# A change to a kernel

A Trainium2 kernel in Tile. Each change is traced through the code before it is run; then its result is given, and at the end why.

## The inputs

From the reference program:

~~~python
D_MODEL = 2048
BATCH = 1
SEQ = 256
DEPTH = 1
GRID_W = 64
CTX_LEN = 256
MLA_HEADS = 8
Q_LORA = 512
KV_LORA = 256
NOPE_DIM = 128
ROPE_DIM = 64
V_DIM = 128
QK_DIM = NOPE_DIM + ROPE_DIM
ROPE_THETA = 10000.0
Q_BLOCK = 128
CHUNK = 128
SGU_GROUPS = 8
SGU_WIDTH = 1024
SGU_GROUP_DIM = SGU_WIDTH // SGU_GROUPS
D_FF = ((8 * D_MODEL // 3 + 255) // 256) * 256
N_BRANCH = 2
N_MOD = 6
EPS = 1e-6
OFF_KVC = Q_LORA
OFF_U = OFF_KVC + KV_LORA + ROPE_DIM
OFF_V = OFF_U + SGU_WIDTH
OFF_GATE = OFF_V + SGU_WIDTH
IN_COLS = OFF_GATE + N_BRANCH * D_MODEL
kernel_name = "hybrid_mla_sgu_prefix_dit_block"
_first_inputs = setup_inputs
_narrow_inputs = setup_inputs
~~~

The reference program's inputs, by name, type and shape:

~~~text
x: float32 [1, 256, 2048]
c: float32 [1, 2048]
ctx: float32 [1, 256, 2048]
c_ctx: float32 [2048]
w_mod: float32 [1, 2048, 12288]
b_mod: float32 [1, 12288]
norm1_g: float32 [1, 2048]
w_in: float32 [1, 2048, 6976]
q_norm_g: float32 [1, 512]
kv_norm_g: float32 [1, 256]
w_uq: float32 [1, 512, 1536]
w_ukv: float32 [1, 256, 2048]
qk_norm_q: float32 [1, 192]
qk_norm_k: float32 [1, 192]
sgu_norm_g: float32 [1, 1024]
sgu_norm_b: float32 [1, 1024]
w_spatial: float32 [1, 8, 128, 128]
b_spatial: float32 [1, 8, 128]
w_br_attn: float32 [1, 1024, 2048]
w_br_sgu: float32 [1, 1024, 2048]
w_out: float32 [1, 2048, 2048]
norm2_g: float32 [1, 2048]
w_ffn_in: float32 [1, 2048, 11264]
w_ffn_out: float32 [1, 5632, 2048]
~~~

## The kernel

This version passes the check below.

~~~python
from contextlib import ExitStack
import numpy as np
import concourse.bass as bass
import concourse.tile as tile
from concourse import mybir
from concourse._compat import with_exitstack
F32 = mybir.dt.float32
F32R = mybir.dt.float32r
AF = mybir.ActivationFunctionType
ALU = mybir.AluOpType
P = 128
D = 2048
KT = D // P
SEQ = 256
CTX = 256
TOK = SEQ + CTX
GRID_W = 64
HEADS = 8
Q_LORA = 512
KV_LORA = 256
NOPE = 128
ROPE = 64
V_DIM = 128
QK_DIM = NOPE + ROPE
CHUNK = 128
GROUPS = 8
SGU_W = 1024
D_FF = 5632
FT = D_FF // P
EPS = 1e-6
OFF_KVC = Q_LORA
OFF_U = OFF_KVC + KV_LORA + ROPE
OFF_V = OFF_U + SGU_W
OFF_GATE = OFF_V + SGU_W
WCOLS = 2048
WHALF = 1024
WPART = 512
RAW_BUFS = 10
MOD2_NOW = ((2, 1), (3, 0), (3, 1))
MOD2_DUE = 7
PM_BUFS = 4
W_BUFS = 8
GATE_RATE = 2.2
ATT_RATE = 2.9
SGU_RATE = 0.0
MOD_RATE = 1.4
KGROUPS = [list(range(a, b)) for a, b in ((0, 2), (2, 4), (4, 6), (6, 8), (8, 12), (12, 16))]
KV_ENDS = [6, 8, 12, 16]
MOD1 = [[0], [1], [2, 3], [4, 5], [6, 7], [8, 9], [10, 11], [12, 13], [14, 15]]
ORDER = "MMCMCCCMCCCCCXMKCMCKCMCKMCCCMCCKCCACCCC"
X2_AT = 8
HOLD_AT = 0
NT_KV, NT_Q, NT_V, NT_U, NT_G = 3, 4, 8, 8, 32
NT_GE = 4
NT_IN = NT_Q + NT_V + NT_U + NT_GE
ATT_GATES = [2, 2, 2, 2, 0, 4, 0, 2]
UQ_GATES = [2, 2, 0, 0, 0, 0]
SGU_GATES = [4, 4]
RW_BMOD, RW_N2, RW_SG, RW_SB, RW_BSP = 0, 16, 20, 22, 24
PR_BMOD = 0
PR_N1 = 96
PR_N2 = PR_N1 + KT
PR_QN = PR_N2 + KT
PR_KVN = PR_QN + 4
PR_GQ = PR_KVN + 2
PR_GK = PR_GQ + 2
PR_END = PR_GK + 2
C_HALF = 2 * P + 2 * SEQ
C_ROW = C_HALF + 2
C_SEL = C_ROW + 4
C_QUAD = C_SEL + 2
CST_END = C_QUAD + P
def in_chunks():
    out = []
    for g, ks in enumerate(KGROUPS):
        c = max(1, (WCOLS // P) // len(ks))
        out += [(g, list(range(i, min(i + c, NT_IN)))) for i in range(0, NT_IN, c)]
    return out
def kv_groups():
    return [list(range(a, b)) for a, b in zip([0] + KV_ENDS, KV_ENDS)]
@with_exitstack
def block_kernel(
    ctx: ExitStack,
    tc: tile.TileContext,
    xT: bass.AP,
    cxT: bass.AP,
    cT: bass.AP,
    prm_d: bass.AP,
    cst_d: bass.AP,
    wmod1: bass.AP,
    wmod2: bass.AP,
    win: bass.AP,
    wkv: bass.AP,
    wgate: bass.AP,
    wuq: bass.AP,
    wuk: bass.AP,
    wuv: bass.AP,
    wsp: bass.AP,
    rows: bass.AP,
    xN: bass.AP,
    wbrs: bass.AP,
    wbra: bass.AP,
    wout: bass.AP,
    wffi: bass.AP,
    wffo: bass.AP,
    out: bass.AP,
):
    nc = tc.nc
    V = nc.vector
    S = nc.scalar
    cp = ctx.enter_context(tc.tile_pool(name="cp", bufs=1))
    wp = ctx.enter_context(tc.tile_pool(name="wp", bufs=W_BUFS))
    gp = ctx.enter_context(tc.tile_pool(name="gp", bufs=60))
    sp = ctx.enter_context(tc.tile_pool(name="sp", bufs=8))
    dp = ctx.enter_context(tc.tile_pool(name="dp", bufs=1, space=bass.MemoryType.DRAM))
    pm = ctx.enter_context(tc.tile_pool(name="pm", bufs=PM_BUFS, space=bass.MemoryType.PSUM))
    pa = ctx.enter_context(tc.tile_pool(name="pa", bufs=8 - PM_BUFS, space=bass.MemoryType.PSUM))
    cnt = [0]
    def uid():
        cnt[0] += 1
        return cnt[0]
    def slot(dt=F32):
        return gp.tile([P, 512], dt, tag="g", name=f"g{uid()}")
    def small(cols, name, bufs=8):
        return sp.tile([P, cols], F32, tag=name, name=f"{name}{uid()}", bufs=bufs)
    def mmbank():
        return pm.tile([P, 512], F32, tag="mm", name=f"mm{uid()}")
    def auxbank():
        return pa.tile([P, 512], F32, tag="aux", name=f"ax{uid()}")
    prm = cp.tile([P, PR_END], F32, name="prm")
    c_sb = cp.tile([P, KT, 2], F32, name="c_sb")
    cst = cp.tile([P, CST_END], F32, name="cst")
    nc.sync.dma_start(c_sb, cT)
    ones = cp.tile([P, P], F32, name="ones")
    V.memset(ones, 1.0)
    ident = cst[:, 0:P]
    perm = cst[:, P:2 * P]
    rcos = cst[:, 2 * P:2 * P + SEQ]
    rsin = cst[:, 2 * P + SEQ:2 * P + 2 * SEQ]
    quad = cst[:, C_QUAD:C_QUAD + P]
    sel2 = cst[:, C_SEL:C_SEL + 2]
    def load_act(src):
        out = []
        for p in range(KT // 2):
            t = slot()
            nc.sync.dma_start(t.rearrange("p (k t) -> p k t", k=2), src[p])
            out.append(t)
        return out
    xs = load_act(xT)
    nc.sync.dma_start(prm, prm_d)
    nc.sync.dma_start(cst, cst_d)
    def pcol(i):
        return prm[:, i:i + 1]
    silw = cp.tile([P, KT * 2 + 32], F32, name="silw")
    V.memset(silw[:, KT * 2:], 0.0)
    sil = silw[:, 0:KT * 2].rearrange("p (k a) -> p k a", a=2)
    S.activation(sil, c_sb, AF.Silu)
    point5 = cp.tile([P, 32], F32, name="point5")
    V.memset(point5, 0.5)
    unit = cp.tile([P, 64], F32, name="unit")
    V.memset(unit, 0.0)
    V.memset(unit[:, 32:33], 1.0)
    b1p = cp.tile([P, KT], F32, name="b1p")
    V.tensor_scalar_add(b1p, prm[:, PR_BMOD + KT:PR_BMOD + 2 * KT], 1.0)
    eps = cp.tile([P, 1], F32, name="eps")
    V.memset(eps, EPS)
    class W:
        def __init__(self, src, ncols, split=True):
            self.raw = []
            self.parts = []
            for s in range(0, ncols, WHALF):
                n = min(WHALF, ncols - s)
                raw = wp.tile([P, WHALF], F32, tag="raw", name=f"raw{uid()}", bufs=RAW_BUFS)
                nc.sync.dma_start(raw[:, :n], src[P * s:P * (s + n)].rearrange("(p f) -> p f", p=P))
                self.raw.append(raw)
                if split:
                    for q in range(0, n, WPART):
                        e = min(WPART, n - q)
                        hi = wp.tile([P, WPART], F32R, tag="whi", name=f"whi{uid()}")
                        lo = wp.tile([P, WPART], F32R, tag="wlo", name=f"wlo{uid()}")
                        S.activation(hi[:, :e], raw[:, q:q + e], AF.Copy)
                        V.tensor_tensor(out=lo[:, :e], in0=raw[:, q:q + e], in1=hi[:, :e].bitcast(F32),
                                        op=ALU.subtract)
                        self.parts.append((hi, lo))
        def cols(self, c0, n=P):
            hi, lo = self.parts[c0 // WPART]
            c0 %= WPART
            return hi[:, c0:c0 + n], lo[:, c0:c0 + n]
    def flat(ap, off, ncols):
        return ap[off:off + P * ncols]
    def mm(out, lhsT, rhs, start=True, stop=True):
        nc.tensor.matmul(out, lhsT, rhs, start=start, stop=stop)
    def mm3(out, a, b, start, stop):
        mm(out, a[0], b[0], start, False)
        mm(out, a[0], b[1], False, False)
        mm(out, a[1], b[0], False, stop)
    def mm_wide(ps, a, act, start, stop):
        if not stop:
            mm(ps, a[0], act, start, False)
            mm(ps[:, 0:256], a[1], act[:, 0:256], False, False)
        else:
            mm(ps[:, 0:256], a[1], act[:, 0:256], start, False)
            mm(ps, a[0], act, False, True)
    def mm_wides(pss, parts, act, start, stop):
        def whole():
            for ps, a in zip(pss, parts):
                mm(ps, a[0], act, start, stop)
        def first():
            for ps, a in zip(pss, parts):
                mm(ps[:, 0:256], a[1], act[:, 0:256], start and stop, False)
        for step in (first, whole) if stop else (whole, first):
            step()
    def row_bcast(i):
        t = slot()
        nc.sync.dma_start(t, rows[i:i + 1, :].to_broadcast([P, 512]))
        return t
    def split_to(dst_hi, dst_lo, src):
        S.activation(dst_hi, src, AF.Copy)
        V.tensor_tensor(out=dst_lo, in0=src, in1=dst_hi.bitcast(F32), op=ALU.subtract)
    def hilo(t):
        return t[:, 0:256], t[:, 256:512]
    def rsqrt(dst, var, n):
        pp = dst.shape[0]
        a = slot()[:pp, :n]
        b = slot()[:pp, :n]
        S.activation(a, var, AF.Sqrt)
        V.reciprocal(a, a)
        V.tensor_tensor(out=b, in0=var, in1=a, op=ALU.mult)
        V.scalar_tensor_tensor(out=b, in0=b, scalar=-0.5, in1=a, op0=ALU.mult, op1=ALU.mult)
        V.scalar_tensor_tensor(out=dst, in0=b, scalar=1.5, in1=a, op0=ALU.add, op1=ALU.mult)
    def rms_rstd(dst, ps, dim, n):
        v = slot()[:dst.shape[0], :n]
        V.tensor_scalar(out=v, in0=ps, scalar1=1.0 / dim, scalar2=EPS, op0=ALU.mult, op1=ALU.add)
        rsqrt(dst, v, n)
    rst = cp.tile([P, TOK], F32, name="rst")
    ssum = auxbank()
    def quads(ps, i, n, lhsT, rhs):
        q = 32 * (i % 4)
        mm(ps[q:q + 32], lhsT, rhs, i < 4, i >= n - 4)
    def stats(tiles, off):
        part = auxbank()
        for p in range(KT // 2):
            sq = slot()
            S.activation(sq, tiles[p], AF.Square)
            for k in range(2):
                quads(part[:, 0:256], 2 * p + k, KT, ones[:, 0:32], sq[:, k * 256:(k + 1) * 256])
        e = slot()
        S.activation(e[:, 0:256], part[:, 0:256], AF.Copy)
        mm(ssum[:, off:off + 256], quad, e[:, 0:256])
        rms_rstd(rst[:, off:off + 256], ssum[:, off:off + 256], D, 256)
    stats(xs, 0)
    hs = {}
    hc = {}
    late = []
    mod1_off = [0]
    def mod1_item(ks):
        n = len(ks)
        ps = auxbank()
        for s in range(2):
            w = W(flat(wmod1, mod1_off[0], KT * n * P), KT * n * P, split=False)
            mod1_off[0] += P * KT * n * P
            per = WHALF // (n * P)
            for k in range(KT):
                quads(ps[:, s * n * P:(s + 1) * n * P], k, KT, silw[:, 2 * k:2 * k + 32],
                      w.raw[k // per][:, k % per * n * P:(k % per + 1) * n * P])
        e = slot()
        S.activation(e[:, :2 * n * P], ps[:, :2 * n * P], AF.Copy)
        mp = auxbank()
        for i in range(2 * n):
            nc.tensor.transpose(mp[:, i * P:(i + 1) * P], e[:, i * P:(i + 1) * P], ident)
        m = small(8, "m1")
        V.tensor_reduce(out=m[:, 0:4 * n].rearrange("p (i s) -> p i s", s=2),
                        in_=mp[:, 0:2 * n * P].rearrange("p (i q s) -> p i s q", i=2 * n, q=4)[:, :, 0:2, :],
                        op=ALU.add, axis=mybir.AxisListType.X)
        def per_ch(c, i):
            return c[:, i + ks[0]:i + ks[0] + n].unsqueeze(2).to_broadcast([P, n, 2])
        def parts(t, i):
            return t[:, 2 * n * i:2 * n * (i + 1)].rearrange("p (j s) -> p j s", j=n)
        sh, sc = parts(m, 0), parts(m, 1)
        V.tensor_tensor(out=sh, in0=sh, in1=per_ch(prm, PR_BMOD), op=ALU.add)
        V.tensor_tensor(out=sc, in0=sc, in1=per_ch(b1p, 0), op=ALU.add)
        V.tensor_tensor(out=sc, in0=sc, in1=per_ch(prm, PR_N1), op=ALU.mult)
        def apply(tiles, store, s):
            hh = slot()[:, :n * 256]
            V.tensor_tensor(out=hh.rearrange("p (k t) -> p k t", k=n),
                            in0=tiles[ks[0] // 2][:, ks[0] % 2 * 256:ks[0] % 2 * 256 + n * 256].rearrange(
                                "p (k t) -> p k t", k=n),
                            in1=rst[:, s * 256:(s + 1) * 256].unsqueeze(1).to_broadcast([P, n, 256]),
                            op=ALU.mult)
            for jj, k in enumerate(ks):
                v = hh[:, jj * 256:(jj + 1) * 256]
                S.activation(v, v, AF.Identity, bias=m[:, 2 * jj + s:2 * jj + s + 1],
                             scale=m[:, 2 * n + 2 * jj + s:2 * n + 1 + 2 * jj + s])
                t = slot(F32R)
                split_to(t[:, 0:256], t[:, 256:512], v)
                store[k] = t
        apply(xs, hs, 0)
        late.append(lambda: apply(cxs, hc, 1))
        if cxs:
            late.pop()()
    sh2 = cp.tile([P, KT], F32, name="sh2")
    g1b, sc2b, g2b = [], [], []
    def mod2_items():
        due = []
        def shift(b):
            c0 = PR_BMOD + 3 * KT + b * 8
            V.tensor_tensor(out=sh2[:, b * 8:(b + 1) * 8], in0=sh2[:, b * 8:(b + 1) * 8], in1=prm[:, c0:c0 + 8],
                            op=ALU.add)
        def finish(s, b, h, t):
            bias = row_bcast(RW_BMOD + s * 4 + 2 * b + h)
            V.tensor_tensor(out=bias, in0=t, in1=bias, op=ALU.add)
            if s == 2:
                n2 = row_bcast(RW_N2 + 2 * b + h)
                V.scalar_tensor_tensor(out=bias, in0=bias, scalar=1.0, in1=n2, op0=ALU.add, op1=ALU.mult)
            (g1b if s == 0 else sc2b if s == 2 else g2b).append(bias)
        for s in (1, 0, 2, 3):
            for b in range(2):
                acc = wp.tile([P, WHALF], F32, tag="acc", name=f"acc{uid()}", bufs=1)
                for k in range(KT):
                    w = W(flat(wmod2, ((s * 2 + b) * KT + k) * P * WHALF, WHALF), WHALF, split=False)
                    if k == 0:
                        V.tensor_scalar_mul(acc, w.raw[0], sil[:, k, 0:1])
                    else:
                        V.scalar_tensor_tensor(out=acc, in0=w.raw[0], scalar=sil[:, k, 0:1], in1=acc,
                                               op0=ALU.mult, op1=ALU.add)
                    if k == MOD2_DUE:
                        for f in due:
                            f()
                        due.clear()
                    if k < KT - 1:
                        yield
                if (s, b) in MOD2_NOW:
                    for h in range(2):
                        ps = auxbank()
                        mm(ps, ones, acc[:, h * 512:(h + 1) * 512])
                        finish(s, b, h, ps)
                    yield
                    continue
                ps = auxbank()
                for q in range(4):
                    mm(ps[32 * q:32 * q + 32, 0:256], ones[:, 0:32], acc[:, 256 * q:256 * q + 256])
                e = slot()
                S.activation(e[:, 0:256], ps[:, 0:256], AF.Copy)
                m_d = dp.tile([4, 256], F32, name=f"m_d{uid()}")
                for q in range(4):
                    nc.gpsimd.dma_start(m_d[q:q + 1, :], e[32 * q:32 * q + 1, 0:256])
                if s == 1:
                    nc.gpsimd.dma_start(sh2[:, b * 8:(b + 1) * 8], m_d.rearrange("q (j p) -> p (q j)", p=P))
                    due.append(lambda b=b: shift(b))
                for h in range(2 if s != 1 else 0):
                    t = slot()
                    nc.gpsimd.dma_start(t.rearrange("p (q f) -> p q f", q=2),
                                        m_d[2 * h:2 * h + 2, :].unsqueeze(0).to_broadcast([P, 2, 256]))
                    due.append(lambda s=s, b=b, h=h, t=t: finish(s, b, h, t))
                yield
    bg = mod2_items()
    bg_state = [0.0, 0]
    def background(rate):
        bg_state[0] += rate
        while bg_state[0] >= 1.0:
            bg_state[0] -= 1.0
            if next(bg, 1) is None:
                bg_state[1] += 1
    def background_until(n):
        while bg_state[1] < n:
            if next(bg, 1) is not None:
                break
            bg_state[1] += 1
    def rotate(dst, t):
        ps = auxbank()
        mm(ps[:, 0:256], perm, t)
        u = slot()[:, 0:256]
        V.tensor_tensor(out=u, in0=ps[:, 0:256], in1=rsin, op=ALU.mult)
        V.tensor_tensor(out=dst, in0=t, in1=rcos, op=ALU.mult)
        V.tensor_tensor(out=dst, in0=dst, in1=u, op=ALU.add)
    qn, kvn = [], []
    kr_sq, krot = slot(), slot()
    def latents(acc_q, acc_kv):
        ps = auxbank()
        for i in range(2):
            sq = slot()
            S.activation(sq, acc_q[i], AF.Square)
            for k in range(2):
                mm(ps[:, 0:256], ones, sq[:, k * 256:(k + 1) * 256], i + k == 0, i + k == 2)
        rq0 = slot()
        rms_rstd(rq0[:, 0:256], ps[:, 0:256], Q_LORA, 256)
        for k in range(4):
            v = slot()[:, 0:256]
            V.scalar_tensor_tensor(out=v, in0=acc_q[k // 2][:, (k % 2) * 256:(k % 2 + 1) * 256],
                                   scalar=pcol(PR_QN + k), in1=rq0[:, 0:256], op0=ALU.mult, op1=ALU.mult)
            t = slot(F32R)
            split_to(t[:, 0:256], t[:, 256:512], v)
            qn.append(t)
        ps = auxbank()
        for k in range(2):
            sq = slot()
            S.activation(sq, acc_kv[k], AF.Square)
            mm(ps, ones, sq, k == 0, k == 1)
        rk0 = slot()
        rms_rstd(rk0, ps, KV_LORA, 512)
        for k in range(2):
            v = slot()
            V.scalar_tensor_tensor(out=v, in0=acc_kv[k], scalar=pcol(PR_KVN + k), in1=rk0,
                                   op0=ALU.mult, op1=ALU.mult)
            hi, lo = slot(F32R), slot(F32R)
            split_to(hi, lo, v)
            kvn.append((hi, lo))
        S.activation(kr_sq, acc_kv[2], AF.Square)
        kg = slot()
        V.tensor_scalar_mul(kg, acc_kv[2], pcol(PR_GK + 1))
        rotate(krot[:, 0:256], kg[:, 0:256])
        V.tensor_copy(krot[:, 256:512], kg[:, 256:512])
    acc = [slot() for _ in range(NT_IN // 2)]
    chunks = in_chunks()
    cxs = []
    ng = len(KGROUPS)
    done = [0]
    off = [0]
    def load_ctx():
        cxs.extend(load_act(cxT))
        stats(cxs, 256)
        for f in late:
            f()
        late.clear()
    pcur = {}
    def in_chunk(g, ts):
        ks = KGROUPS[g]
        nk = len(ks)
        n = len(ts) * nk * P
        w = W(flat(win, off[0], n), n)
        off[0] += P * n
        for ti, t in enumerate(ts):
            i, h = divmod(t, 2)
            if h == 0:
                pcur[i] = mmbank()
            ps = pcur[i]
            for ki, k in enumerate(ks):
                mm3(ps[:, h * 256:(h + 1) * 256], w.cols((ti * nk + ki) * P), hilo(hs[k]),
                    ki == 0, ki == nk - 1)
            if h == 1 and g == 0:
                S.activation(acc[i], ps, AF.Copy)
            elif h == 1:
                V.tensor_tensor(out=acc[i], in0=ps, in1=acc[i], op=ALU.add)
    acc_kv = [slot() for _ in range(NT_KV)]
    koff = [0]
    def kv_chunk(ks):
        nk = len(ks)
        w = W(flat(wkv, koff[0], NT_KV * nk * P), NT_KV * nk * P)
        koff[0] += P * NT_KV * nk * P
        for t in range(NT_KV):
            ps = mmbank()
            for src, o in ((hs, 0), (hc, 256)):
                for ki, k in enumerate(ks):
                    mm3(ps[:, o:o + 256], w.cols((t * nk + ki) * P), hilo(src[k]), ki == 0, ki == nk - 1)
            if ks[0] == 0:
                S.activation(acc_kv[t], ps, AF.Copy)
            else:
                V.tensor_tensor(out=acc_kv[t], in0=ps, in1=acc_kv[t], op=ALU.add)
    todo = {"M": [lambda ks=ks: mod1_item(ks) for ks in MOD1],
            "X": [load_ctx],
            "C": [lambda c=c: in_chunk(*c) for c in chunks],
            "K": [lambda ks=ks: kv_chunk(ks) for ks in kv_groups()],
            "A": [lambda: latents(acc[0:2], acc_kv)]}
    for o in ORDER:
        todo[o].pop(0)()
    acc_v = [acc[2 + i] for i in range(4)]
    acc_u = [acc[6 + i] for i in range(4)]
    gate_a, gate_b = acc[(NT_IN - NT_GE) // 2:], []
    sgo = []
    raw_gates = list(gate_a)
    def sigmoids():
        for d in raw_gates:
            S.activation(d, d, AF.Sigmoid)
        raw_gates.clear()
    def fill_items():
        for i in range((NT_G - NT_GE) // 2):
            d = slot()
            pair = [mmbank(), mmbank()]
            for c in range(2):
                w = W(flat(wgate, (2 * i + c) * P * WCOLS, WCOLS), WCOLS)
                for kk in range(KT // 2):
                    k = c * (KT // 2) + kk
                    mm_wides(pair, [w.cols((2 * kk + h) * P) for h in range(2)], hs[k], k == 0, k == KT - 1)
                if c == 0:
                    yield
            for h, ps in enumerate(pair):
                v = d[:, h * 256:(h + 1) * 256]
                S.activation(v, ps[:, 256:512], AF.Copy)
                V.tensor_tensor(out=v, in0=ps[:, 0:256], in1=v, op=ALU.add)
            raw_gates.append(d)
            (gate_b if i < NT_G // 4 else gate_a).append(d)
            yield
        sigmoids()
        for i in range(8):
            w = W(flat(wbrs, i * P * WCOLS, WCOLS), WCOLS)
            ps = mmbank()
            for j in range(2):
                for k in range(8):
                    mm3(ps[:, j * 256:(j + 1) * 256], w.cols((j * 8 + k) * P), hilo(sgo[k]), k == 0, k == 7)
            V.tensor_tensor(out=gate_b[i], in0=ps, in1=gate_b[i], op=ALU.mult)
            yield
    gi = fill_items()
    def fill(n, rate):
        for _ in range(n):
            if next(gi, 1) is None:
                background(rate)
    sw = [slot() for _ in range(2)]
    for i in range(2):
        nc.sync.dma_start(sw[i], wsp[i])
    sb = [row_bcast(RW_BSP + i) for i in range(2)]
    sg = [row_bcast(RW_SG + i) for i in range(4)]
    for i in range(4):
        S.activation(acc_v[i], acc_v[i], AF.Gelu)
    for i in range(4):
        gelu = S.activation(acc_u[i], acc_u[i], AF.Gelu)
    fill(SGU_GATES[0], SGU_RATE)
    vn = []
    for n in range(2):
        st = small(12, "bst")
        nat = []
        for half in range(2):
            ps = auxbank()
            for i in range(4):
                j = half * 4 + i
                nc.tensor.transpose(ps[:, i * P:(i + 1) * P],
                                    acc_v[j // 2][:, (j % 2) * 256 + n * P:(j % 2) * 256 + (n + 1) * P], ident)
            d = slot()
            S.activation(d, ps, AF.Copy)
            V.bn_stats(out=st[:, half * 6:(half + 1) * 6], in_=d)
            nat.append(d)
        mv = small(2, "bag")
        V.bn_aggr(out=mv, in_=st.rearrange("p (a b) -> p a b", b=6))
        va = small(1, "bva")
        V.tensor_scalar_add(va, mv[:, 1:2], EPS)
        rs = small(1, "brs")
        with tc.issue_after(gelu.ins):
            rsqrt(rs, va, 1)
        for half in range(2):
            d = nat[half]
            V.tensor_scalar(out=d, in0=d, scalar1=mv[:, 0:1], scalar2=rs, op0=ALU.subtract, op1=ALU.mult)
            V.tensor_tensor(out=d, in0=d, in1=sg[half], op=ALU.mult)
            V.tensor_tensor(out=d, in0=d, in1=sg[2 + half], op=ALU.add)
        vn.append(nat)
    fill(SGU_GATES[1], SGU_RATE)
    for g in range(GROUPS):
        ps = auxbank()
        for n in range(2):
            mm(ps[:, n * P:(n + 1) * P], vn[n][g // 4][:, (g % 4) * P:(g % 4 + 1) * P],
               sw[g // 4][:, (g % 4) * P:(g % 4 + 1) * P])
        v = slot()[:, 0:256]
        V.tensor_tensor(out=v.rearrange("p (n t) -> p n t", n=2),
                        in0=ps[:, 0:256].rearrange("p (n t) -> p n t", n=2),
                        in1=sb[g // 4][:, (g % 4) * P:(g % 4 + 1) * P].unsqueeze(1).to_broadcast([P, 2, P]),
                        op=ALU.add)
        V.tensor_tensor(out=v, in0=v, in1=acc_u[g // 2][:, (g % 2) * 256:(g % 2 + 1) * 256], op=ALU.mult)
        t = slot(F32R)
        split_to(t[:, 0:256], t[:, 256:512], v)
        sgo.append(t)
    qnope = []
    qrot = []
    qsq = []
    for c in range(3):
        w = W(flat(wuq, c * P * WCOLS, WCOLS), WCOLS)
        for i in range(2):
            ps = mmbank()
            for h in range(2):
                for k in range(4):
                    mm3(ps[:, h * 256:(h + 1) * 256], w.cols(((2 * i + h) * 4 + k) * P), hilo(qn[k]),
                        k == 0, k == 3)
            sq = slot()
            S.activation(sq, ps, AF.Square)
            qsq.append(sq)
            d = slot()
            if c < 2:
                S.activation(d, ps, AF.Copy, scale=pcol(PR_GQ))
                qnope.append(d)
            else:
                S.activation(d, ps, AF.Copy, scale=pcol(PR_GQ + 1))
                r = slot()
                for h in range(2):
                    rotate(r[:, h * 256:(h + 1) * 256], d[:, h * 256:(h + 1) * 256])
                    qrot.append(r[:, h * 256:(h + 1) * 256])
        fill(UQ_GATES[c], GATE_RATE)
    qs4 = auxbank()
    for e in range(2):
        for p in range(4):
            mm(qs4[32 * p:32 * p + 32, e * 256:(e + 1) * 256], unit[:, 32:64], qsq[p][:, e * 256:(e + 1) * 256],
               True, False)
        for p in range(4):
            mm(qs4[32 * p:32 * p + 32, e * 256:(e + 1) * 256], cst[:, C_HALF + e:C_HALF + e + 32],
               qsq[4 + p // 2][:, (p % 2) * 256:(p % 2 + 1) * 256], False, True)
    q4 = slot()
    S.activation(q4, qs4, AF.Copy)
    qss = auxbank()
    for i in range(4):
        c0 = i % 2 * 256 + i // 2 * P
        mm(qss[:, 4 * i:4 * i + 4], q4[:, c0:c0 + P], cst[:, C_ROW:C_ROW + 4])
    rq = cp.tile([P, 16], F32, name="rq")
    rms_rstd(rq, qss[:, 0:16], QK_DIM, 16)
    nrq = cp.tile([P, 16], F32, name="nrq")
    V.tensor_scalar_mul(rq, rq, QK_DIM ** -0.5)
    V.tensor_scalar_mul(nrq, rq, -1.0)
    fill(UQ_GATES[3], GATE_RATE)
    kss = auxbank()
    for i in range(4):
        mm(kss[32 * i:32 * i + 32, :], point5, kr_sq, True, False)
    kn, ksq = [], []
    w = W(flat(wuk, 0, WCOLS), WCOLS)
    for h in range(HEADS):
        ps = mmbank()
        for k in range(2):
            mm3(ps, w.cols((h * 2 + k) * P), kvn[k], k == 0, k == 1)
        sq = slot()
        S.activation(sq, ps, AF.Square)
        d = slot()
        S.activation(d, ps, AF.Copy, scale=pcol(PR_GK))
        kn.append(d)
        ksq.append(sq)
        if h % 4 == 3:
            for q in range(4):
                mm(kss[32 * q:32 * q + 32, :], unit[:, 32 - h // 4:64 - h // 4], ksq[h - 3 + q], False, h >= 4)
    rk = slot()
    rms_rstd(rk, kss, QK_DIM, 512)
    rk_d = dp.tile([HEADS, TOK], F32, name="rk_d")
    for i in range(4):
        nc.gpsimd.dma_start(rk_d[2 * i:2 * i + 2, :], rk[32 * i:32 * i + 2, :])
    fill(UQ_GATES[4], GATE_RATE)
    vals = []
    w = W(flat(wuv, 0, WCOLS), WCOLS)
    for tt in range(4):
        for half in range(2):
            ps = mmbank()
            for k in range(2):
                a = (kvn[k][0][:, tt * P:(tt + 1) * P], kvn[k][1][:, tt * P:(tt + 1) * P])
                mm3(ps, a, w.cols(k * 1024 + half * 512, 512), k == 0, k == 1)
            d = slot()
            S.activation(d, ps, AF.Copy)
            vals.append(d)
    fill(UQ_GATES[5], GATE_RATE)
    ao = []
    for p in range(HEADS // 2):
        pair = (2 * p, 2 * p + 1)
        rkb, pts = {}, {}
        for h in pair:
            rkb[h] = slot()
            r = 2 * (h % 4) + h // 4
            nc.gpsimd.dma_start(rkb[h], rk_d[r:r + 1, :].to_broadcast([P, 512]))
        for qt in range(2):
            ps = [auxbank(), auxbank()]
            for e, h in enumerate(pair):
                mm(ps[e], qnope[p][:, e * 256 + qt * P:e * 256 + (qt + 1) * P], kn[h], True, False)
            for e in range(2):
                rows64 = slice(e * ROPE, (e + 1) * ROPE)
                mm(ps[e], qrot[p][rows64, qt * P:(qt + 1) * P], krot[rows64, :], False, True)
            for e, h in enumerate(pair):
                t = slot()
                mx = small(1, "mx")
                V.tensor_tensor_reduce(out=t, in0=ps[e], in1=rkb[h], scale=1.0, scalar=-3.0e38,
                                       op0=ALU.mult, op1=ALU.max, accum_out=mx)
                col = qt * 8 + e * 4 + p
                nb = small(1, "nb")
                V.tensor_tensor(out=nb, in0=mx, in1=nrq[:, col:col + 1], op=ALU.mult)
                sm = small(1, "sm")
                exp = S.activation(t, t, AF.Exp, bias=nb, scale=rq[:, col:col + 1], accum_out=sm)
                V.reciprocal(sm, sm)
                V.tensor_scalar_mul(t, t, sm)
                tp = auxbank()
                for k in range(4):
                    nc.tensor.transpose(tp[:, k * P:(k + 1) * P], t[:, k * P:(k + 1) * P], ident)
                pt = slot()
                S.activation(pt, tp, AF.Copy)
                pts[h, qt] = pt
            fill(ATT_GATES[2 * p + qt], ATT_RATE)
        for h in pair:
            ops = auxbank()
            for qt in range(2):
                for k in range(4):
                    mm(ops[:, qt * P:(qt + 1) * P], vals[k * 2 + h // 4][:, (h % 4) * P:(h % 4 + 1) * P],
                       pts[h, qt][:, k * P:(k + 1) * P], k == 0, k == 3)
            t = slot(F32R)
            split_to(t[:, 0:256], t[:, 256:512], ops[:, 0:256])
            ao.append(t)
    xn = [[slot() for _ in range(4)] for _ in range(2)]
    for tt in range(2):
        for cb in range(4):
            nc.sync.dma_start(xn[tt][cb], xN[tt * P:(tt + 1) * P, cb * 512:(cb + 1) * 512])
    with tc.issue_after(exp.ins):
        sigmoids()
    fill(40, MOD_RATE)
    mg = []
    for i in range(8):
        w = W(flat(wbra, i * P * WCOLS, WCOLS), WCOLS)
        ps = mmbank()
        for j in range(2):
            for k in range(8):
                mm3(ps[:, j * 256:(j + 1) * 256], w.cols((j * 8 + k) * P), hilo(ao[k]), k == 0, k == 7)
        V.tensor_tensor(out=gate_a[i], in0=ps, in1=gate_a[i], op=ALU.mult)
        V.tensor_tensor(out=gate_a[i], in0=gate_a[i], in1=gate_b[i], op=ALU.add)
        for j in range(2):
            t = slot(F32R)
            split_to(t[:, 0:256], t[:, 256:512], gate_a[i][:, j * 256:(j + 1) * 256])
            mg.append(t)
        background(MOD_RATE)
    def project(src, w_d, cb, nk, rate, last=1):
        ps = [mmbank(), mmbank()]
        c = 0
        while c < nk // 4:
            n = last if c == nk // 4 - last else 1
            ws = [W(flat(w_d, (cb * (nk // 4) + c + i) * P * WCOLS, WCOLS), WCOLS) for i in range(n)]
            order = [(i, tt) for i in range(4 * n) for tt in range(2)]
            if c + n == nk // 4:
                order.sort(key=lambda o: o[1])
            for i, tt in order:
                k = c * 4 + i
                a = (src[k][:, tt * P:(tt + 1) * P], src[k][:, 256 + tt * P:256 + (tt + 1) * P])
                mm3(ps[tt], a, ws[i // 4].cols(i % 4 * 512, 512), k == 0, k == nk - 1)
            for _ in range(n):
                background(rate)
            c += n
        return ps
    ss = cp.tile([P, 2, 4], F32, name="ss")
    xg = [[None] * 4, [None] * 4]
    def scaled(cb, tt):
        xg[tt][cb] = slot()
        V.tensor_tensor(out=xg[tt][cb], in0=xn[tt][cb], in1=sc2b[cb], op=ALU.mult)
    for cb in range(4):
        if cb == 3:
            background_until(96)
            for i in range(3):
                for tt in range(2):
                    scaled(i, tt)
            most = []
            for tt in range(2):
                m = small(1, "most", 2)
                V.tensor_reduce(out=m, in_=ss[:, tt, 0:3], op=ALU.add, axis=mybir.AxisListType.X)
                V.tensor_scalar(out=m, in0=m, scalar1=1.0 / D, scalar2=EPS, op0=ALU.mult, op1=ALU.add)
                most.append(m)
            warm = small(1, "warm", 1)
            S.activation(warm, most[1], AF.Sqrt)
        ps = project(mg, wout, cb, KT, MOD_RATE if cb < 3 else 0.0, 2 if cb == 3 else 1)
        for tt in range(2):
            t = slot()
            V.tensor_tensor(out=t, in0=ps[tt], in1=g1b[cb], op=ALU.mult)
            xv = xn[tt][cb]
            V.tensor_tensor(out=xv, in0=t, in1=xv, op=ALU.add)
            S.activation(t, xv, AF.Square, accum_out=ss[:, tt, cb:cb + 1])
    dg = []
    for tt in range(2):
        a, b = small(1, "ra", 2), small(1, "rb", 2)
        S.activation(a, ss[:, tt, 3:4], AF.Sqrt, bias=most[tt], scale=1.0 / D)
        var = small(1, "s2", 2)
        V.scalar_tensor_tensor(out=var, in0=ss[:, tt, 3:4], scalar=1.0 / D, in1=most[tt], op0=ALU.mult, op1=ALU.add)
        V.reciprocal(a, a)
        V.tensor_tensor(out=b, in0=var, in1=a, op=ALU.mult)
        V.scalar_tensor_tensor(out=b, in0=b, scalar=-0.5, in1=a, op0=ALU.mult, op1=ALU.mult)
        V.scalar_tensor_tensor(out=b, in0=b, scalar=1.5, in1=a, op0=ALU.add, op1=ALU.mult)
        d = sp.tile([P, P], F32, tag="dg", name=f"dg{uid()}", bufs=2)
        ready = V.tensor_scalar_mul(d, ident, b)
        dg.append(d)
    with tc.issue_after(ready.ins):
        for tt in range(2):
            scaled(3, tt)
    h2 = []
    norm_ps = {}
    def turned(kps, tt):
        for kp in kps:
            if tt == 0:
                norm_ps[kp] = auxbank()
            for jj in range(2):
                k = 2 * kp + jj
                mm(norm_ps[kp][:, jj * 256 + tt * P:jj * 256 + (tt + 1) * P],
                   xg[tt][k // 4][:, (k % 4) * P:(k % 4 + 1) * P], dg[tt])
    turned(range(4), 0)
    for kp in range(KT // 2):
        if kp >= 4:
            turned([kp], 0)
        turned([kp], 1)
        ps = norm_ps[kp]
        for jj in range(2):
            k = 2 * kp + jj
            pv = ps[:, jj * 256:(jj + 1) * 256]
            t = slot(F32R)
            hi = S.activation(t[:, 0:256], pv, AF.Identity, bias=sh2[:, k:k + 1])
            lo = V.scalar_tensor_tensor(out=t[:, 256:512], in0=pv, scalar=sh2[:, k:k + 1],
                                        in1=t[:, 0:256].bitcast(F32), op0=ALU.add, op1=ALU.subtract)
            if k == HOLD_AT:
                hold = [hi, lo]
            h2.append(t)
    hid = []
    x2 = {}
    for f in range(FT):
        if f == X2_AT:
            for tt in range(2):
                for cb in range(0, 4, 2):
                    t = wp.tile([P, WHALF], F32, tag="raw", name=f"x2{uid()}", bufs=RAW_BUFS)
                    for i in range(2):
                        x2[tt, cb + i] = t[:, i * 512:(i + 1) * 512]
                        S.activation(x2[tt, cb + i], xn[tt][cb + i], AF.Copy)
        v = slot()
        pair = [mmbank(), mmbank()]
        for c in range(2):
            with ExitStack() as held:
                for i in hold if 2 * f + c == 1 else []:
                    held.enter_context(tc.issue_after(i.ins))
                w = W(flat(wffi, (2 * f + c) * P * WCOLS, WCOLS), WCOLS)
            for kk in range(KT // 2):
                k = c * (KT // 2) + kk
                mm_wides(pair, [w.cols((2 * kk + s) * P) for s in range(2)], h2[k], k == 0, k == KT - 1)
        for s, ps in enumerate(pair):
            d = v[:, s * 256:(s + 1) * 256]
            S.activation(d, ps[:, 256:512], AF.Copy)
            V.tensor_tensor(out=d, in0=ps[:, 0:256], in1=d, op=ALU.add)
        S.activation(v[:, 0:256], v[:, 0:256], AF.Silu)
        V.tensor_tensor(out=v[:, 0:256], in0=v[:, 256:512], in1=v[:, 0:256], op=ALU.mult)
        t = slot(F32R)
        split_to(t[:, 0:256], t[:, 256:512], v[:, 0:256])
        hid.append(t)
    for cb in range(4):
        ps = project(hid, wffo, cb, FT, 1.45)
        background_until(96 + 16 * (cb // 2 + 1))
        for tt in range(2):
            t = slot()
            for h in range(0, 512, 256):
                V.tensor_tensor(out=t[:, h:h + 256], in0=ps[tt][:, h:h + 256], in1=g2b[cb][:, h:h + 256], op=ALU.mult)
                V.tensor_tensor(out=t[:, h:h + 256], in0=t[:, h:h + 256], in1=x2[tt, cb][:, h:h + 256], op=ALU.add)
                nc.sync.dma_start(out[tt * P:(tt + 1) * P, cb * 512 + h:cb * 512 + h + 256], t[:, h:h + 256])
def _chunk(a):
    a = a.reshape(P, -1)
    return [np.ascontiguousarray(a[:, i:i + WHALF]).reshape(-1) for i in range(0, a.shape[1], WHALF)]
def _nat(w):
    K, N = w.shape
    a = w.reshape(K // 512, 4, P, N // 512, 512)
    return np.concatenate([
        x for n in range(N // 512) for k in range(K // 512) for x in _chunk(a[k, :, :, n].transpose(1, 0, 2))])
def _pack(w, ktiles, groups):
    K, N = w.shape
    a = w.reshape(K // P, P, N // P, P)
    return np.concatenate([
        x for g in groups for x in _chunk(a[:, :, g][ktiles].transpose(1, 2, 0, 3))])
def _layout(inp):
    f = np.float32
    inp = {k: np.asarray(v) for k, v in inp.items()}
    o = {}
    def actT(a):
        return np.ascontiguousarray(a.T.reshape(KT // 2, 2, P, a.shape[0]).transpose(0, 2, 1, 3))
    o["xT"] = actT(inp["x"][0])
    o["cxT"] = actT(inp["ctx"][0])
    cc = np.stack([inp["c"][0], inp["c_ctx"]], axis=-1)
    o["cT"] = np.ascontiguousarray(cc.reshape(KT, P, 2).transpose(1, 0, 2))
    def cols(v):
        return v.reshape(-1, P).T
    gq, gk = inp["qk_norm_q"][0], inp["qk_norm_k"][0]
    o["prm"] = np.ascontiguousarray(np.concatenate([
        cols(inp["b_mod"][0]), cols(inp["norm1_g"][0]), cols(inp["norm2_g"][0]),
        cols(inp["q_norm_g"][0]), cols(inp["kv_norm_g"][0]),
        cols(gq[:NOPE]), cols(np.tile(gq[NOPE:], 2)),
        cols(gk[:NOPE]), cols(np.tile(gk[NOPE:], 2))], axis=1))
    q = ROPE // 4
    perm = np.zeros((P, P), f)
    for p in range(P):
        b, r = divmod(p, 2 * q)
        perm[b * 2 * q + (r + q) % (2 * q), p] = 1.0
    sel_half = np.zeros((P, 2), f)
    sel_half[:ROPE, 0] = 1.0
    sel_half[ROPE:, 1] = 1.0
    sel_row = np.zeros((P, 4), f)
    sel_row[np.arange(0, P, 32), np.arange(4)] = 1.0
    sel2 = np.zeros((P, 2), f)
    sel2[0::32, 0] = 1.0
    sel2[1::32, 1] = 1.0
    quad = np.zeros((P, P), f)
    quad[0::32] = 1.0
    n = np.arange(SEQ)
    nf = ROPE // 4
    freqs = (f(10000.0) ** (-np.arange(nf, dtype=f) / f(nf))).astype(f)
    row = (n // GRID_W).astype(f)[:, None] * freqs[None, :]
    col = (n % GRID_W).astype(f)[:, None] * freqs[None, :]
    cosb, sinb = [], []
    for ang in (row, col):
        c, s = np.cos(ang).astype(f).T, np.sin(ang).astype(f).T
        cosb += [c, c]
        sinb += [-s, s]
    cosb = np.concatenate(cosb * 2, axis=0)
    sinb = np.concatenate(sinb * 2, axis=0)
    o["cst"] = np.ascontiguousarray(np.concatenate([
        np.eye(P, dtype=f), perm, cosb, sinb, sel_half, sel_row, sel2, quad], axis=1).astype(f))
    wm = inp["w_mod"][0]
    allk = list(range(KT))
    w1 = wm[:, :2 * D].reshape(KT, P, 2, KT, P)
    o["wmod1"] = np.concatenate([
        x for ks in MOD1 for s in range(2) for x in _chunk(w1[:, :, s, ks].transpose(1, 0, 2, 3))])
    w2 = wm[:, 2 * D:].reshape(KT, P, 4, 2, WHALF)
    o["wmod2"] = np.ascontiguousarray(w2.transpose(2, 3, 0, 1, 4)).reshape(-1)
    wi = inp["w_in"][0]
    kr = wi[:, OFF_KVC + KV_LORA:OFF_U]
    kv = np.concatenate([wi[:, OFF_KVC:OFF_KVC + KV_LORA], kr, kr], axis=1)
    o["wkv"] = np.concatenate([_pack(kv, ks, [list(range(NT_KV))]) for ks in kv_groups()])
    ge = OFF_GATE + NT_GE * P
    wg = np.concatenate([wi[:, OFF_GATE + D:], wi[:, ge:OFF_GATE + D]], axis=1)
    wg = wg.reshape(2, KT // 2, P, (NT_G - NT_GE) // 2, 2, P)
    o["wgate"] = np.concatenate([
        x for i in range((NT_G - NT_GE) // 2) for c in range(2) for x in _chunk(wg[c, :, :, i].transpose(1, 0, 2, 3))])
    a = np.concatenate([wi[:, :OFF_KVC], wi[:, OFF_V:OFF_GATE], wi[:, OFF_U:OFF_V], wi[:, OFF_GATE:ge]], axis=1)
    a = a.reshape(KT, P, NT_IN, P)
    o["win"] = np.concatenate([
        x for g, ts in in_chunks() for x in _chunk(a[KGROUPS[g]][:, :, ts].transpose(1, 2, 0, 3))])
    wq = inp["w_uq"][0].reshape(Q_LORA, HEADS, QK_DIM)
    wq = np.concatenate([wq[:, :, :NOPE].reshape(Q_LORA, -1), wq[:, :, NOPE:].reshape(Q_LORA, -1)], axis=1)
    o["wuq"] = _pack(wq, list(range(4)), [list(range(4 * c, 4 * c + 4)) for c in range(3)])
    wk = inp["w_ukv"][0].reshape(KV_LORA, HEADS, NOPE + V_DIM)
    o["wuk"] = _pack(wk[:, :, :NOPE].reshape(KV_LORA, -1), [0, 1], [list(range(8))])
    o["wuv"] = np.concatenate(_chunk(wk[:, :, NOPE:].reshape(2, P, HEADS * V_DIM).transpose(1, 0, 2)))
    ws = inp["w_spatial"][0].transpose(2, 0, 1)
    o["wsp"] = np.ascontiguousarray(ws.reshape(P, 2, 512).transpose(1, 0, 2))
    o["rows"] = np.ascontiguousarray(np.concatenate([
        inp["b_mod"][0][2 * D:], inp["norm2_g"][0], inp["sgu_norm_g"][0], inp["sgu_norm_b"][0],
        inp["b_spatial"][0].reshape(-1)]).reshape(-1, 512))
    o["xN"] = np.ascontiguousarray(inp["x"][0])
    pairs = [[2 * i, 2 * i + 1] for i in range(8)]
    o["wbrs"] = _pack(inp["w_br_sgu"][0], list(range(8)), pairs)
    o["wbra"] = _pack(inp["w_br_attn"][0], list(range(8)), pairs)
    o["wout"] = _nat(inp["w_out"][0])
    wf = inp["w_ffn_in"][0].reshape(2, KT // 2, P, 2, FT, P)
    o["wffi"] = np.concatenate([
        x for t in range(FT) for c in range(2) for x in _chunk(wf[c, :, :, :, t].transpose(1, 0, 2, 3))])
    o["wffo"] = _nat(inp["w_ffn_out"][0])
    return o
_INS = ["xT", "cxT", "cT", "prm", "cst", "wmod1", "wmod2", "win", "wkv", "wgate", "wuq", "wuk", "wuv", "wsp", "rows", "xN",
        "wbrs", "wbra", "wout", "wffi", "wffo"]
def kernel(**inputs):
    import numpy as _np
    import concourse.bacc as _bacc
    import concourse.tile as _tile
    from concourse import mybir as _mybir
    from concourse.bass_utils import run_bass_kernel_spmd as _run
    laid = _layout(inputs)
    nc = _bacc.Bacc("TRN2", target_bir_lowering=False, num_devices=1)
    arrays, args = {}, []
    for name in _INS:
        a = _np.ascontiguousarray(laid[name])
        arrays[f"in_{name}_dram"] = a
        args.append(nc.dram_tensor(f"in_{name}_dram", a.shape, _mybir.dt.from_np(a.dtype), kind="ExternalInput").ap())
    args.append(nc.dram_tensor("out_0_dram", (SEQ, D), _mybir.dt.from_np(_np.dtype("float32")),
                               kind="ExternalOutput").ap())
    with _tile.TileContext(nc) as tc:
        block_kernel(tc, *args)
    r = _run(nc, [arrays], core_ids=[0])
    return r.results[0]["out_0_dram"].reshape(1, SEQ, D)
~~~

## The check

Each version is built for the chip and then run in the instruction-level simulator with its race detector on. The run must end, and the outputs must be finite and agree with the reference within bounds. A version can fail by a data race, a semaphore race, a deadlock, NaN or inf, wrong values, a read of memory that it has not written, or a refusal by the build. The simulator fills memory that was never written with NaN and refuses most reads of bytes that still belong to an earlier tile. Tile gives a tile its slot at its first write; tiles of one tag take their slots in the order in which the code first writes them, while other ready work may be reordered; a deadlock over slots is found when the kernel is built.

## Change 1, to the kernel above

~~~diff
--- before.py
+++ after.py
@@ -624,6 +624,13 @@
     rk_d = dp.tile([HEADS, TOK], F32, name="rk_d")
     for i in range(4):
         nc.gpsimd.dma_start(rk_d[2 * i:2 * i + 2, :], rk[32 * i:32 * i + 2, :])
+    rkb = {}
+    def key_rows(p):
+        for h in (2 * p, 2 * p + 1):
+            rkb[h] = slot() if p % 2 == 0 else (rst, cst[:, 2 * P:2 * P + TOK])[h % 2]
+            r = 2 * (h % 4) + h // 4
+            nc.gpsimd.dma_start(rkb[h], rk_d[r:r + 1, :].to_broadcast([P, 512]))
+    key_rows(0)
     fill(UQ_GATES[4], GATE_RATE)
     vals = []
     w = W(flat(wuv, 0, WCOLS), WCOLS)
@@ -640,11 +647,9 @@
     ao = []
     for p in range(HEADS // 2):
         pair = (2 * p, 2 * p + 1)
-        rkb, pts = {}, {}
-        for h in pair:
-            rkb[h] = slot()
-            r = 2 * (h % 4) + h // 4
-            nc.gpsimd.dma_start(rkb[h], rk_d[r:r + 1, :].to_broadcast([P, 512]))
+        pts = {}
+        if p + 1 < HEADS // 2:
+            key_rows(p + 1)
         for qt in range(2):
             ps = [auxbank(), auxbank()]
             for e, h in enumerate(pair):
~~~

### Trace

1. Hunks.
 - Hunk 1, after the `rk_d` stores: a new dict `rkb` and `key_rows(p)`. Even pairs take two `slot()` tiles (tag "g", 60 slots). Odd pairs write `rst` and `cst[:, 2 * P:2 * P + TOK]`. `key_rows(0)` runs before `vals`.
 - Hunk 2, pair loop: the two loads are removed; `pts = {}` stays; `key_rows(p + 1)` runs at the top for p = 0, 1, 2.

2. Which head gets which buffer? `(rst, cst[...])[h % 2]` gives p=1: head 2 to `rst`, head 3 to `cst`; p=3: head 6 to `rst`, head 7 to `cst`. p=0 and p=2 get fresh slots. Row `r = 2 * (h % 4) + h // 4` is unchanged: heads 0, 3, 7 give 0, 6, 7. Every head 0..7 is loaded once before its `V.tensor_tensor_reduce(... in1=rkb[h] ...)`. No key is missing.

3. Shapes. `rst` is [128, 512]. The `cst` slice is columns 256 to 768, and `C_HALF` = 256 + 512 = 768, so the write ends where `sel_half` begins. `ident` (0..127) and `perm` (128..255) stay below it. Both are F32 in SBUF, legal for a DMA and for VectorE, all starting at partition 0. It closes at `C_HALF = 2 * P + 2 * SEQ`.

4. Are the overwritten constants dead? The slice is exactly `rcos` and `rsin`, read only in `rotate`. `rotate` is called in `latents` (item "A") and in the wuq loop at c=2. Both are traced before `key_rows(1)`. `rst` is read in `apply`, and the last calls are in the `ORDER` loop: `load_ctx` drains `late`, and later items pop at once because `cxs` is filled. Nothing reads either later. Tile sees the write after those reads as a WAR dependency on the same tile, so it waits.

5. Does the prefetch overwrite a row still in use? `key_rows(1)` is written in p=0, read in p=1. `key_rows(3)` is traced at the top of p=2, after all p=1 reads of `rst` and `cst`, and tracked as WAR. In p=2 the operands are `rkb[4]`, `rkb[5]`, which are slots. The Trainium skill's DMA page warns that a queue does not order one DMA after another; here the `rk_d` store-to-load edge is a tracked RAW, with a completion wait made by Tile.

6. Can the earlier slots starve the "g" tag? Live when `key_rows(0)` is traced: hs 16, kvn 4, krot 1, gates 2 + 6 = 8 (SGU fills 8 yields, UQ fills 4), sgo 8, qnope 4, rotated q tiles 2, kn 8: 51, plus `rk` until its stores finish. With two rows: 53. The `vals` phase adds up to eight: the seventh makes 60, which fits. The eighth would make 61 if kvn were still held. Its first write is `S.activation(d, ps, AF.Copy)`, which follows the matmuls that are the last readers of kvn, and these need only an "mm" bank of four. So four slots are released first, and 57 remain. The background has advanced only 8 items by then, short of the 16 that first create an `e` tile. This fits with no reserve at the seventh.

7. p=0: the two rows are as before, 57 live, and `key_rows(1)` takes no slot. p=1 starts with hs 16, krot 1, gates 10, sgo 8, qnope 3, q tiles 2, kn 6, vals 8, ao 2 = 56; rows 4 and 5 make 58, as rows 2 and 3 did. After qt=0, two pts make 60 and the next gate would be 61, but the qt=1 score matmuls need only aux banks and free qnope[1], kn[2], kn[3] and the first q tile.

8. New in p=1 is that the rows survive qt=1. Live then: 16 + 1 + 11 + 8 + 2 + 1 + 4 + 8 + 2 + 2 rows + 2 pts = 57. Each `t` is dead before its `pt` is written, since `pt` follows the transposes. Four pts make 59, the next gate 60. If the background's `e` comes here (item 32), it asks for a 61st. The matmuls into `ops` need no "g" slot, read the pts last, and fit beside its bank among four aux banks, so slots come free.

9. p=2 starts at 58, equal to the earlier total; p=3 takes no row slots, so it is lighter. `e` tiles are released by gpsimd DMAs that need no later slot. The row DMAs on that queue wait only for earlier readers, so no cycle forms.

10. Weighing. The riskiest access is the DMA onto `rcos`/`rsin`, closed by `rotate` being called for the last time in the wuq loop; the tightest count is the seventh `vals` tile at 60 of 60, relieved by the final kvn matmuls. No value changes and no unordered access was found. The remaining risk is the scheduler's handling of the full slot pool. The forecast is a pass.

Verdict before the run: it passes the check (chance of passing: 84 in 100).

### Result

The version passed the check. It also gave the right result on a Trainium2 chip.

## Why change 1 passed

A near version deadlocked:

~~~text
DeadlockException: Deadlock detected!
Tile acc1007_4833 (needed by I-4836, InstTensorScalarPtr from kernel.py::322) is waiting for a slot of tag 'acc' of pool 'wp' (bufs=1); all of that tag's slots are held by acc773_3907.
[cut]
~~~

From that version to this one:

~~~diff
--- before.py
+++ after.py
@@ -628,5 +628,5 @@
     def key_rows(p):
         for h in (2 * p, 2 * p + 1):
-            rkb[h] = slot()
+            rkb[h] = slot() if p % 2 == 0 else (rst, cst[:, 2 * P:2 * P + TOK])[h % 2]
             r = 2 * (h % 4) + h // 4
             nc.gpsimd.dma_start(rkb[h], rk_d[r:r + 1, :].to_broadcast([P, 512]))
~~~

The easiest place to break is the "g" pool of 60 in pair 0. At its start hs 16, `krot` 1, gates 8, sgo 8, qnope 4, rotated q 2, kn 8 and vals 8 make 55. The rows of pair 0 make 57.

The near version adds pair 1's rows as slots: 59. The first head's `t` makes 60 and, freed by its transposes, passes its place to `pt`. The second head's `t` is a 61st. Nothing frees a tile: pair 0's rows, `qnope` and `kn` are read again at `qt` 1, whose score banks come after the second head's `tp` in tag "aux", and that `tp` needs the missing `t`.

The background's `ps` for a finished `acc` is also an aux bank, later in that order, so `acc773` likely stays held and `acc1007` waits. The message is cut and names only that end. The rule is the stated one: tiles of one tag are first written in code order.

The line `rkb[h] = slot() if p % 2 == 0 else (rst, cst[:, 2 * P:2 * P + TOK])[h % 2]` puts odd pairs in dead memory, so pair 0 stays at 57: one `pt` and the second `t` make 59, the gate 60. `rotate` and `apply` have made their last reads by then.

The trace in hindsight. Step 4 decided the reuse, and step 7's 57 decided the slots, though pair 0 was not walked through its second head's `t`, where the near version sticks. Step 9, "wait only for earlier readers", is false: the rows of pairs 0 and 2 also wait for a "g" slot, which they get at 53 and 58. Step 10, "the tightest count is the seventh `vals` tile at 60 of 60", is false: steps 7 and 8 themselves reach a demand of 61, relieved by the score matmuls and the `ops` matmuls. The other totals (51, 53, 57, 58) recount correctly. The result settles the doubt about the scheduler and a full pool.

To carry over. When a prefetch lengthens the life of tiles in a nearly full tag, count live slots through the second head of the first iteration, and check whether the instructions that would free a slot need banks of another tag that are queued behind the stuck tile.
